# A change to a kernel

A Trainium2 kernel in Tile. Each change is traced through the code before it is run; then its result is given, and at the end why.

## The inputs

From the reference program:

~~~python
D_MODEL = 2048
BATCH = 1
SEQ = 256
DEPTH = 2
DEC_BATCH = 8
DEC_SEQ = 8
PAST_LEN = 2048
PAGE_SIZE = 128
GLA_HEADS = 4
GLA_KEY_DIM = D_MODEL // 2
GLA_VAL_DIM = D_MODEL
GLA_HEAD_K = GLA_KEY_DIM // GLA_HEADS
GLA_HEAD_V = GLA_VAL_DIM // GLA_HEADS
GLA_GATE_RANK = 16
GLA_GATE_TAU = 16.0
GLA_CHUNK = 64
GLA_IN_WIDTH = 2 * GLA_KEY_DIM + 2 * GLA_VAL_DIM + GLA_GATE_RANK
SG_WIDTH = D_MODEL
SG_GROUPS = 8
SG_GROUP_DIM = SG_WIDTH // SG_GROUPS
SG_CHUNK = 128
D_FF = 4 * D_MODEL
N_MIXERS = 2
N_GLA = (DEPTH + 1) // 2
N_SG = DEPTH // 2
DEEPNORM_ALPHA = (2.0 * DEPTH) ** 0.25
DEEPNORM_BETA = (8.0 * DEPTH) ** -0.25
LN_EPS = 1e-5
HEAD_NORM_EPS = 1e-6
kernel_name = "gla_gmlp_hybrid_deepnorm_step"
_drawn_inputs = setup_inputs
def setup_inputs(seed: int = 0) -> dict:
    key = jax.random.key(seed)
    ks = jax.random.split(key, 24)
    nrm = lambda k, shape, s: jax.random.normal(k, shape, jnp.float32) * s
    return {
        "x_prompt": nrm(ks[0], (BATCH, SEQ, D_MODEL), 1.0),
        "x_sample": nrm(ks[1], (DEC_BATCH, DEC_SEQ, D_MODEL), 1.0),
        "state_gla": nrm(ks[2], (N_GLA, DEC_BATCH, GLA_HEADS, GLA_HEAD_K, GLA_HEAD_V), 1.0),
        "gla_w_in": nrm(ks[3], (N_GLA, D_MODEL, GLA_IN_WIDTH), D_MODEL ** -0.5),
        "gla_w_gate": nrm(ks[4], (N_GLA, GLA_GATE_RANK, GLA_KEY_DIM), GLA_GATE_RANK ** -0.5),
        "gla_b_gate": nrm(ks[5], (N_GLA, GLA_KEY_DIM), 0.1),
        "gla_norm_g": 1.0 + nrm(ks[6], (N_GLA, GLA_HEADS, GLA_HEAD_V), 0.02),
        "gla_w_out": nrm(ks[7], (N_GLA, GLA_VAL_DIM, D_MODEL), GLA_VAL_DIM ** -0.5 * DEEPNORM_BETA),
        "sg_w_in": nrm(ks[8], (N_SG, D_MODEL, 2 * SG_WIDTH), D_MODEL ** -0.5),
        "sg_b_in": nrm(ks[9], (N_SG, 2 * SG_WIDTH), 0.02),
        "sg_v_norm_g": 1.0 + nrm(ks[10], (N_SG, SG_WIDTH), 0.02),
        "sg_v_norm_b": nrm(ks[11], (N_SG, SG_WIDTH), 0.02),
        "sg_w_spatial": nrm(ks[12], (N_SG, SG_GROUPS, SG_CHUNK, SG_CHUNK), SG_CHUNK ** -0.5),
        "sg_b_spatial": 1.0 + nrm(ks[13], (N_SG, SG_GROUPS, SG_CHUNK), 0.02),
        "sg_w_out": nrm(ks[14], (N_SG, SG_WIDTH, D_MODEL), SG_WIDTH ** -0.5 * DEEPNORM_BETA),
        "mlp_w1": nrm(ks[15], (DEPTH, D_MODEL, D_FF), D_MODEL ** -0.5),
        "mlp_w2": nrm(ks[16], (DEPTH, D_FF, D_MODEL), D_FF ** -0.5 * DEEPNORM_BETA),
        "ln1_g": 1.0 + nrm(ks[17], (DEPTH, D_MODEL), 0.02),
        "ln1_b": nrm(ks[18], (DEPTH, D_MODEL), 0.02),
        "ln2_g": 1.0 + nrm(ks[19], (DEPTH, D_MODEL), 0.02),
        "ln2_b": nrm(ks[20], (DEPTH, D_MODEL), 0.02),
    }
def setup_inputs(seed=0):
    import zlib
    import numpy as np
    out = dict(_drawn_inputs(seed))
    spreads = {}
    factors = {'gla_norm_g': 22.099, 'sg_v_norm_g': 8.079, 'sg_v_norm_b': 8.262, 'sg_b_spatial': 26.13}
    for name, (base, spread) in spreads.items():
        noise = np.random.default_rng([zlib.crc32(name.encode()), seed]).standard_normal(out[name].shape)
        drawn = base * np.exp(spread * noise) if base else spread * noise
        out[name] = __import__('jax').numpy.asarray(drawn.astype(out[name].dtype))
    for name, factor in factors.items():
        out[name] = (out[name] * factor).astype(out[name].dtype)
    return out
~~~

## The kernel

This version passes the check below.

~~~python
from contextlib import ExitStack
import concourse.bass as bass
import concourse.tile as tile
from concourse import mybir
from concourse._compat import with_exitstack
from concourse.masks import make_identity
F32 = mybir.dt.float32
F32R = mybir.dt.float32r
I32 = mybir.dt.int32
AF = mybir.ActivationFunctionType
ALU = mybir.AluOpType
AX = mybir.AxisListType
P = 128
D = 2048
KT = D // P
TP = 256
DB, DS = 8, 8
T = TP + DB * DS
TW = T + 2
H = 4
DK, DV = 256, 512
CH = 64
NCH = TP // CH
ALPHA = (2.0 * 2) ** 0.25
LN_EPS = 1e-5
HEAD_EPS = 1e-6
TAU = 16.0
UK = 4
UN = 256
NU = KT // UK
WARM = 9
LINE = 64
BIG = KT * T + LINE
V_BG, V_NG = 0, 8
V_L1G, V_L1B, V_L2G, V_L2B = 24, 56, 88, 120
V_SB, V_SG, V_SBB = 152, 184, 200
V_N = 216
class Ring:
    def __init__(self, pool, tag):
        self.pool, self.tag, self.gap = pool, tag, False
    def part(self, p, name):
        t = self.pool.tile([P, UK, UN], F32R, tag=p + self.tag, name=name)
        if not self.gap:
            self.pool.tile([P, LINE // 4], F32, tag="gap", name=name + "_gap", bufs=1)
            self.gap = True
        return t
class Side:
    def __init__(self, steps, units):
        self.steps, self.units = list(steps), units
    def __call__(self):
        n = -(-len(self.steps) // max(self.units, 1))
        self.units -= 1
        for _ in range(n):
            self.steps.pop(0)()
    def flush(self):
        while self.steps:
            self.steps.pop(0)()
@with_exitstack
def step_kernel(ctx: ExitStack, tc: tile.TileContext, A):
    nc = tc.nc
    uid = [0]
    def nm(s):
        uid[0] += 1
        return f"{s}_{uid[0]}"
    cp = ctx.enter_context(tc.tile_pool(name="cp", bufs=1))
    big = ctx.enter_context(tc.tile_pool(name="big", bufs=1))
    wraw = ctx.enter_context(tc.tile_pool(name="wraw", bufs=3))
    wa = ctx.enter_context(tc.tile_pool(name="wa", bufs=4))
    mm = ctx.enter_context(tc.tile_pool(name="mm", bufs=4, space=bass.MemoryType.PSUM))
    gls = ExitStack()
    gl = gls.enter_context(tc.tile_pool(name="gl", bufs=4, space=bass.MemoryType.PSUM))
    mx = None
    rings = [Ring(wa, "a")]
    turn = [0]
    banks = [0]
    units = [0]
    def mmtile(n=T):
        if mx is not None:
            banks[0] = (banks[0] + 1) % 6
        return (mx if banks[0] > 3 else mm).tile([P, n], F32, tag="mm", name=nm("mm"), padded_shape=[P, 512])
    def gltile(n=512):
        return gl.tile([P, n], F32, tag="gl", name=nm("gl"), padded_shape=[P, 512])
    vec = cp.tile([P, V_N], F32, tag="vec", name="vec")
    nc.gpsimd.dma_start(vec[:], A["vec"])
    ident = cp.tile([P, P], F32, tag="ident", name="ident")
    make_identity(nc, ident[:])
    ones = cp.tile([P, P], F32, tag="ones", name="ones")
    nc.vector.memset(ones[:], 1.0)
    ones_r = cp.tile([P, P], F32R, tag="ones_r", name="ones_r")
    nc.vector.memset(ones_r[:].bitcast(F32), 1.0)
    eps_l = cp.tile([P, 1], F32, tag="epsl", name="eps_l")
    nc.vector.memset(eps_l[:], LN_EPS)
    eps_h = cp.tile([P, 1], F32, tag="epsh", name="eps_h")
    nc.vector.memset(eps_h[:], HEAD_EPS)
    cp.tile([P, LINE - 8], F32, tag="fill", name="fill")
    def col(c):
        return vec[:, c : c + 1]
    def unit(w, row0, q, col0, ring):
        raw = wraw.tile([P, UK, UN], F32, tag="raw", name=nm("raw"))
        src = w[row0 // (UK * P) + q, col0 // UN]
        hi = ring.part("h", nm("wh"))
        lo = ring.part("l", nm("wl"))
        units[0] += 1
        step = 2 if units[0] <= 2 else UK
        for k in range(0, UK, step):
            nc.sync.dma_start(raw[:, k : k + step, :], src[:, k : k + step, :])
        step = 1 if units[0] == 1 else step
        for k in range(0, UK, step):
            ks = slice(k, k + step)
            if units[0] == 1:
                before_unit(k)
            nc.scalar.copy(hi[:, ks, :], raw[:, ks, :])
            nc.vector.tensor_sub(lo[:, ks, :], raw[:, ks, :], hi[:, ks, :].bitcast(F32))
        return hi, lo
    def warm_up():
        ps = gltile(P)
        for _ in range(WARM):
            nc.tensor.matmul(ps[:], ones[:], ones[:], start=True, stop=True)
    def next_ring():
        turn[0] += 1
        return rings[turn[0] % len(rings)]
    def mm3(ps, wh, wl, kk, n, rh, rl, k, c0, cn, first, last):
        s = slice(n * P, (n + 1) * P)
        x_h, x_l = rh[:, k, c0 : c0 + cn], rl[:, k, c0 : c0 + cn]
        nc.tensor.matmul(ps, wl[:, kk, s], x_h, start=first, stop=False)
        nc.tensor.matmul(ps, wh[:, kk, s], x_l, start=False, stop=False)
        nc.tensor.matmul(ps, wh[:, kk, s], x_h, start=False, stop=last)
    def group(w, row0, cols, rh, rl, evict, side=None, width=T, before=None):
        ps = [mmtile(width) for _ in range(2 * len(cols))]
        for q in range(NU):
            if before is not None:
                before(q)
            for i, c in enumerate(cols):
                wh, wl = unit(w, row0, q, c, next_ring())
                for n in range(2):
                    for kk in range(UK):
                        k = q * UK + kk
                        mm3(ps[2 * i + n][:], wh, wl, kk, n, rh, rl, k, 0, width, k == 0, k == KT - 1)
                if side is not None:
                    side()
        for n in range(2 * len(cols)):
            evict(n, ps[n])
    def rsqrt(out, src, scale, eps, eps_t, pool):
        w = pool.tile([P, T], F32, tag="nw", name=nm("nw"), bufs=1)
        y = pool.tile([P, T], F32, tag="ny", name=nm("ny"), bufs=1)
        nc.scalar.activation(y[:], src, AF.Abs_reciprocal_sqrt, bias=eps_t[:], scale=scale)
        nc.vector.tensor_scalar(w[:], src, -0.5 * scale, -0.5 * eps, op0=ALU.mult, op1=ALU.add)
        nc.vector.tensor_mul(w[:], w[:], y[:])
        nc.vector.tensor_mul(w[:], w[:], y[:])
        nc.vector.scalar_tensor_tensor(out, w[:], 1.5, y[:], op0=ALU.add, op1=ALU.mult)
    lp = l2 = z = None
    w_in = A["gla_w_in"]
    C_Q, C_K, C_V, C_R = 0, H * DK, 2 * H * DK, 2 * H * DK + H * DV
    def bigtile(tag, dt, name, width=T):
        t = (lp if tag == "b1" else big).tile([P, BIG], dt, tag=tag, name=nm(name))
        start = LINE // 2 if width == T else 0
        return t[:, start : start + KT * width].rearrange("p (k t) -> p k t", t=width)
    def parts(pair, name, width=T):
        return bigtile(pair + "0", F32R, name + "h", width), bigtile(pair + "1", F32R, name + "l", width)
    xh, xl = parts("a", "x")
    o_all = bigtile("b0", F32, "o_all")
    gst = ExitStack()
    gp = gst.enter_context(tc.tile_pool(name="gp", bufs=1))
    g2 = gst.enter_context(tc.tile_pool(name="g2", bufs=2))
    g3 = gst.enter_context(tc.tile_pool(name="g3", bufs=4))
    xT = A["xT"].rearrange("(k p) t -> p k t", p=P)
    def x_in(q):
        raws = []
        for k in range(4 * q, 4 * q + 4, 2):
            raw = g3.tile([P, 2, DV], F32, tag="st", name=nm("xr"))
            (nc.sync if q else nc.scalar).dma_start(raw[:, :, 0:T], xT[:, k : k + 2, :])
            raws.append(raw)
        return raws
    def x_parts(ks, xr):
        nc.scalar.copy(xh[:, ks, 0:T], xr)
        nc.vector.tensor_sub(xl[:, ks, 0:T], xr, xh[:, ks, 0:T].bitcast(F32))
    def load_x(q):
        for i, raw in enumerate(x_in(q)):
            x_parts(slice(4 * q + 2 * i, 4 * q + 2 * i + 2), raw[:, :, 0:T])
    first_x = x_in(0)
    def before_unit(k):
        x_parts(slice(k, k + 1), first_x[k // 2][:, k % 2 : k % 2 + 1, 0:T])
    smask = gp.tile([P, T], F32, tag="smask", name="smask")
    nc.vector.memset(smask[:], 1.0)
    nc.vector.memset(smask[:, 0:TP:CH], 0.0)
    nc.vector.memset(smask[:, TP:T:DS], 0.0)
    W0, W1 = TP, TP - P
    mf = gp.tile([P, DV], F32, tag="kip", name="mf")[:, 0 : W0 + W1]
    nc.gpsimd.memset(mf, 1.0)
    for c0, w in ((0, W0), (W0, W1)):
        nc.gpsimd.affine_select(out=mf[:, c0 : c0 + w], in_=mf[:, c0 : c0 + w], compare_op=ALU.is_ge, fill=0.0,
                                base=0, pattern=[[1, w]], channel_multiplier=-1)
    mask_p = gp.tile([P, W0 + W1], I32, tag="maskp", name="mask_p")
    nc.vector.tensor_copy(mask_p[:], mf)
    ms2 = []
    for c in range(2):
        m = gp.tile([P, 4, DS], F32, tag=f"ms{c}", name=f"ms{c}")
        nc.gpsimd.memset(m[:], 1.0)
        nc.gpsimd.affine_select(out=m[:], in_=m[:], compare_op=ALU.is_ge, fill=0.0, base=-DS * c,
                                pattern=[[-32, 4], [0, DS]], channel_multiplier=1)
        nc.gpsimd.affine_select(out=m[:], in_=m[:], compare_op=ALU.is_ge, fill=0.0, base=DS * c,
                                pattern=[[32, 4], [1, DS]], channel_multiplier=-1)
        ms2.append(m)
    nc.vector.tensor_add(ms2[0][:], ms2[0][:], ms2[1][:])
    mask_s = gp.tile([P, 4, DS], I32, tag="masks", name="mask_s")
    nc.vector.tensor_copy(mask_s[:], ms2[0][:])
    scp = gp.tile([P, W0 + W1], F32, tag="scp", name="scp")
    nc.gpsimd.memset(scp[:], 0.0)
    scs = gp.tile([P, 2, 32], F32, tag="scs", name="scs")
    nc.gpsimd.memset(scs[:], 0.0)
    scst = gp.tile([P, 2, P], F32R, tag="scst", name="scst")
    nc.gpsimd.memset(scst[:].bitcast(F32), 0.0)
    QW = P + DS
    qm = gp.tile([P, 2, DB * QW], F32R, tag="qm", name="qm")
    nc.gpsimd.memset(qm[:].bitcast(F32), 0.0)
    fac = gp.tile([P, 2, 9], F32, tag="fac", name="fac")
    nc.vector.memset(fac[:], 1.0)
    kz = gp.tile([P, 4, 2, 2, P], F32R, tag="kz", name="kz")
    nc.gpsimd.memset(kz[:].bitcast(F32), 0.0)
    glow = gp.tile([96, T], F32R, tag="glow", name="glow")
    wgr = gp.tile([P, 2, TP], F32, tag="sq", name="wgr")[:, 0, :].rearrange("p (k n) -> p k n", n=16)
    wg2 = gp.tile([96, H * DK], F32R, tag="wg2", name="wg2")
    def load_gates():
        nc.sync.dma_start(wgr, A["gla_w_low"])
        wgr2 = gp.tile([P, 4, DV], F32, tag="vtp", name="wgr2")[:].rearrange("p a b -> p (a b)")[:, 0 : H * DK]
        for i in range(6):
            nc.sync.dma_start(wgr2[16 * i : 16 * (i + 1), :], A["gla_w_gate"])
        nc.scalar.copy(wg2[:], wgr2[0:96])
        nc.vector.tensor_sub(wg2[64:96, :], wgr2[64:96], wg2[64:96, :].bitcast(F32))
    def low_gate():
        wgp = []
        for i in range(2):
            t = g3.tile([P, 2, DV], F32R, tag="st", name=nm("wgp"))
            v = t[:].rearrange("p a (b c) -> p (a b) c", c=P)
            nc.vector.memset(t[:].bitcast(F32), 0.0)
            ks = slice(8 * i, 8 * i + 8)
            v3 = v[:, :, 0:96].rearrange("p k (c h n) -> p k c h n", c=3, h=2)
            w3 = wgr[:, ks, :].unsqueeze(2).to_broadcast([P, 8, 3, 16])
            nc.scalar.copy(v3[:, :, :, 0, :], w3)
            nc.vector.tensor_sub(v3[:, :, :, 1, :], w3, v3[:, :, :, 0, :].bitcast(F32))
            wgp.append(v)
        ps = gltile(T)
        for k in range(KT):
            lhs = wgp[k // 8][:, k % 8, :]
            nc.tensor.matmul(ps[:], lhs, xl[:, k, 0:T], start=(k == 0), stop=False)
            nc.tensor.matmul(ps[:], lhs, xh[:, k, 0:T], start=False, stop=(k == KT - 1))
        nc.scalar.copy(glow[:], ps[0:96, :])
        nc.vector.tensor_sub(glow[32:64, :], ps[32:64, :], glow[32:64, :].bitcast(F32))
    S0 = A["state"]
    SO = A["o_state_s"]
    def bc4(ap):
        return ap.rearrange("p (b o t) -> p b o t", b=DB, o=1)
    def pairs(t):
        return t[:].rearrange("p (a v f) -> p a v f", a=2, v=2)
    def chunks(ap):
        return ap.rearrange("p (n w) -> p n w", w=CH)
    def gather(dst, blk, q, queue=nc.gpsimd):
        n = blk.shape[1] // P
        src = blk.rearrange("p (n q f) -> p n q f", q=4, f=32)
        out = dst.rearrange("p (n i f) -> p n i f", i=4, f=32)
        for i in range(4):
            queue.dma_start(out[32 * q : 32 * (q + 1), :, i, :], src[32 * i : 32 * (i + 1), :, q, :])
    class Head:
        def __init__(hd, h):
            hd.h = h
            hd.eb, hd.ei, hd.ee = {}, {}, {}
        def tiles(hd):
            hd.qd = gp.tile([P, 2, T], F32, tag="qd", name=nm("qd"))
            hd.qx = gp.tile([P, 2, 5 * CH], F32, tag="qx", name=nm("qx"))
            hd.kip = gp.tile([P, 2, TP], F32, tag="kip", name=nm("kip"))
            hd.kte = gp.tile([P, 2, T], F32, tag="kte", name=nm("kte"))
            hd.kis = gp.tile([P, 2, DB, 4, DS], F32, tag="kis", name=nm("kis"))
            hd.ktp = gp.tile([P, 2, 2, P], F32, tag="ktp", name=nm("ktp"))
            hd.va = gp.tile([P, 2, 2, 2, 2, P], F32, tag="vtp", name=nm("va"))
        def vt_prompt(hd, vt, blk):
            return hd.va[:, vt // 2, 0, vt % 2, blk, :]
        def v_prompt(hd, blk):
            return hd.va[:, :, 0, :, blk, :]
        def v_sample(hd, g):
            return hd.va[:, :, 1, :, g, :].bitcast(F32R)
        def gate_logits(hd):
            hd.dec = g2.tile([P, 2, NCH + DB], F32, tag="dec", name=nm("dec"))
            for kt in range(2):
                hd.eb[kt] = g2.tile([P, T], F32, tag="eb", name=nm("eb"))
                hd.ei[kt] = g2.tile([P, T], F32, tag="ei", name=nm("ei"))
                f = 2 * hd.h + kt
                ps = gltile(T)
                nc.tensor.matmul(ps[:], wg2[:, f * P : (f + 1) * P], glow[:], start=True, stop=True)
                nc.scalar.activation(hd.eb[kt][:], ps[:], AF.Abs, bias=col(V_BG + f))
                nc.vector.tensor_scalar(hd.ei[kt][:], ps[:], col(V_BG + f), 0.0, op0=ALU.add, op1=ALU.min)
            for kt in range(2):
                nc.scalar.activation(hd.eb[kt][:], hd.eb[kt][:], AF.Exp, scale=-1.0)
        def gate_sums(hd):
            for kt in range(2):
                b = g = hd.eb[kt]
                mn = hd.ei[kt]
                hd.ee[kt] = ee = g2.tile([P, T], F32, tag="ee", name=nm("ee"))
                nc.scalar.activation(g[:], g[:], AF.Ln, bias=1.0)
                nc.vector.tensor_sub(mn[:], mn[:], g[:])
                nc.vector.tensor_tensor_scan(b[:], smask[:], mn[:], 0.0, op0=ALU.mult, op1=ALU.add)
                for c0, n, w in ((0, NCH, CH), (TP, DB, DS)):
                    v = b[:, c0 : c0 + n * w].rearrange("p (n w) -> p n w", w=w)
                    nc.vector.tensor_sub(
                        ee[:, c0 : c0 + n * w].rearrange("p (n w) -> p n w", w=w),
                        v[:, :, w - 1 : w].to_broadcast([P, n, w]),
                        v,
                    )
        def gate_decays(hd):
            for kt in range(2):
                eb, ei, ee = hd.eb[kt], hd.ei[kt], hd.ee[kt]
                nc.scalar.activation(ei[:], eb[:], AF.Exp, scale=-1.0 / TAU)
                nc.scalar.activation(eb[:], eb[:], AF.Exp, scale=1.0 / TAU)
                nc.scalar.activation(ee[:], ee[:], AF.Exp, scale=1.0 / TAU)
                nc.vector.tensor_copy(hd.dec[:, kt, 0:NCH], eb[:, CH - 1 : TP : CH])
                nc.vector.tensor_copy(hd.dec[:, kt, NCH:], eb[:, TP + DS - 1 : T : DS])
            hd.factors()
        def factors(hd):
            d1, d2, d3 = (hd.dec[:, :, c : c + 1] for c in (1, 2, 3))
            nc.vector.tensor_copy(fac[:, :, 1:2], d1)
            nc.vector.tensor_mul(fac[:, :, 2:3], d1, d2)
            nc.vector.tensor_copy(fac[:, :, 4:5], d2)
            nc.vector.tensor_copy(fac[:, :, 7:8], d3)
            nc.vector.tensor_mul(fac[:, :, 6:7], d2, d3)
            nc.vector.tensor_mul(fac[:, :, 5:6], fac[:, :, 2:3], d3)
        def blocks(hd, pool, tag):
            return pool.tile([P, 4, TP], F32, tag=tag, name=nm("blk"))
        def ev_k(hd, kt, ps):
            ei, ee = hd.ei[kt], hd.ee[kt]
            kte = hd.kte[:, kt, :]
            nc.vector.tensor_mul(kte, ps[:], ee[:])
            nc.vector.tensor_mul(hd.kip[:, kt, :], ps[:, 0:TP], ei[:, 0:TP])
            nc.vector.tensor_mul(
                hd.kis[:, kt],
                bc4(ps[:, TP:T]).to_broadcast([P, DB, 4, DS]),
                bc4(ei[:, TP:T]).to_broadcast([P, DB, 4, DS]),
            )
            kend = g2.tile([P, TP], F32, tag="vfm", name=nm("kend"), bufs=1)
            nc.vector.tensor_mul(chunks(kend[:]), chunks(kte[:, 0:TP]),
                                 fac[:, kt, 5:9].unsqueeze(2).to_broadcast([P, NCH, CH]))
            kst = g2.tile([P, DB, 4, DS], F32, tag="vst", name=nm("kst"))
            two = [P, DB, 2, DS]
            hi = kst[:, :, 0:2, :]
            nc.scalar.copy(hi.bitcast(F32R), bc4(kte[:, TP:T]).to_broadcast(two))
            nc.vector.tensor_sub(kst[:, :, 2:4, :], bc4(kte[:, TP:T]).to_broadcast(two), hi)
            if kt == 0:
                hd.kb = hd.blocks(gp, "blk")
            nc.vector.transpose(hd.kb[:, kt, :], kend[:])
            nc.vector.transpose(hd.kb[:, 2 + kt, :], kst[:].rearrange("p b c t -> p (b c t)"))
            if kt == 1:
                for q in range(4):
                    hd.gather_kz(q)
        def gather_kz(hd, q):
            kb = hd.kb[:].rearrange("p a b -> p (a b)")
            gather(kz[:, q].bitcast(F32).rearrange("p k b f -> p (k b f)"), kb[:, 2 * TP :], q, nc.gpsimd)
        def gather_k(hd, q):
            kb = hd.kb[:].rearrange("p a b -> p (a b)")
            gather(hd.ktp[:].rearrange("p k b f -> p (k b f)"), kb[:, 0 : 2 * TP], q, nc.sync if hd.h == H - 1 else nc.gpsimd)
        def ev_q(hd, kt, ps):
            qd = hd.qd[:, kt, :]
            nc.vector.scalar_tensor_tensor(qd, ps[:], DK ** -0.5, hd.eb[kt][:], op0=ALU.mult, op1=ALU.mult)
            qx = chunks(hd.qx[:, kt, :])
            for c0, n in ((0, 3), (3, 2)):
                nc.vector.tensor_mul(qx[:, c0 : c0 + n, :], chunks(qd[:, (NCH - n) * CH : TP]),
                                     fac[:, kt, c0 : c0 + n].unsqueeze(2).to_broadcast([P, n, CH]))
            qs = qd[:, TP:T].rearrange("p (b t) -> p b t", t=DS)
            qv = qm[:, kt, :].rearrange("p (b w) -> p b w", w=QW)
            nc.scalar.copy(qv[:, :, 0:DS], qs)
            nc.vector.tensor_sub(qv[:, :, DB * DS : DB * DS + DS], qs, qv[:, :, 0:DS].bitcast(F32))
        def ev_v(hd, vt, ps):
            if vt % 2 == 0:
                hd.vb[vt // 2] = hd.blocks(*((g3, "st") if vt else (gp, "blk")))
            vb = hd.vb[vt // 2]
            nc.vector.transpose(vb[:, vt % 2, :], ps[:, 0:TP])
            vst = g2.tile([P, DB, 4, DS], F32, tag="vst", name=nm("vst"))
            two = [P, DB, 2, DS]
            hi = vst[:, :, 0::2, :]
            nc.scalar.copy(hi.bitcast(F32R), bc4(ps[:, TP:T]).to_broadcast(two))
            nc.vector.tensor_sub(vst[:, :, 1::2, :], bc4(ps[:, TP:T]).to_broadcast(two), hi)
            hd.vst.append(vst)
            if vt % 2:
                for v in range(2):
                    nc.vector.transpose(vb[:, 2 + v, :], hd.vst.pop(0)[:].rearrange("p b c t -> p (b c t)"))
        def gather_v(hd, i):
            for q in range(4):
                gather(hd.va[:, i].rearrange("p c v b f -> p (c v b f)"),
                          hd.vb[i][:].rearrange("p a b -> p (a b)"), q)
        def project_kq(hd, side):
            h = hd.h
            def ev(n, ps):
                if n == 0:
                    side.flush()
                (hd.ev_k if n < 2 else hd.ev_q)(n % 2, ps)
            group(w_in, 0, (C_K + h * DK, C_Q + h * DK), xh, xl, ev, side)
        def project_v(hd, side):
            c = C_V + hd.h * DV
            hd.vb, hd.vst = {}, []
            def ev(n, ps):
                if n == 2:
                    if hd.h:
                        side.flush()
                    hd.tiles()
                    hd.gather_v(0)
                hd.ev_v(n, ps)
                if n == 3:
                    hd.gather_v(1)
            if hd.h == 0:
                group(w_in, 0, (c, c + UN), xh, xl, ev, side)
            else:
                for v0 in (0, 2):
                    group(w_in, 0, (c + v0 * P,), xh, xl, lambda n, ps, v0=v0: ev(v0 + n, ps), side)
        def project_r(hd, side):
            hd.sr = []
            def ev(n, ps):
                sr = g2.tile([P, T], F32, tag="sr", name=nm("sr"), bufs=4)
                nc.scalar.activation(sr[:], ps[:], AF.Silu)
                hd.sr.append(sr)
            for v0 in (0, 2):
                group(w_in, 0, (C_R + hd.h * DV + v0 * P,), xh, xl, ev, side)
        def weigh(hd):
            for n in range(4):
                f = 4 * hd.h + n
                o = o_all[:, f, 0:T]
                nc.vector.scalar_tensor_tensor(o, o, col(V_NG + f), hd.sr[n][:], op0=ALU.mult, op1=ALU.mult)
        def finish(hd):
            for n in range(4):
                o = o_all[:, 4 * hd.h + n, 0:T]
                nc.vector.tensor_mul(o, o, hd.rs[:])
        def prompt_scores(hd):
            pc = gltile(W0 + W1)
            for kt in range(2):
                for c in range(NCH):
                    rows = slice((c % 2) * CH, (c % 2 + 1) * CH)
                    d0 = c * CH if c < 2 else W0 + (c - 2) * CH
                    nc.tensor.matmul(pc[rows, d0 : d0 + CH], hd.kip[:, kt, c * CH : (c + 1) * CH],
                                     hd.qd[:, kt, c * CH : (c + 1) * CH], start=(kt == 0 and c < 2),
                                     stop=(kt == 1 and c == NCH - 1))
                    if c < NCH - 1:
                        w = (NCH - 1 - c) * CH
                        rhs = hd.qd[:, kt, TP - CH : TP] if c == 2 else hd.qx[:, kt, 3 * CH * c : 3 * CH * c + w]
                        nc.tensor.matmul(pc[rows, d0 + CH : d0 + CH + w], hd.kte[:, kt, c * CH : (c + 1) * CH], rhs,
                                         start=False, stop=(kt == 1 and c == 2))
            for r0, a, b in ((0, 0, W0 + W1), (CH, CH, W0), (CH, W0 + CH, W0 + W1)):
                rows = slice(r0, r0 + CH)
                nc.vector.copy_predicated(scp[rows, a:b], mask_p[rows, a:b], pc[rows, a:b])
        def prompt_o(hd, i):
            h = hd.h
            if i == 0:
                hd.s1 = gp.tile([P, T], F32, tag="s1", name=nm("s1"))
            s1 = hd.s1
            po = gltile()
            pv = po[:].rearrange("p (v t) -> p v t", t=TP)
            for v in range(2):
                vt = 2 * i + v
                nc.tensor.matmul(pv[:, v, :], hd.vt_prompt(vt, 0), scp[:, 0:W0], start=(v == 0), stop=False)
                nc.tensor.matmul(pv[:, v, P:TP], hd.vt_prompt(vt, 1), scp[:, W0:], start=False, stop=(v == 1))
            nc.scalar.copy(o_all[:, 4 * h + 2 * i : 4 * h + 2 * i + 2, 0:TP], pv)
            sq = gp.tile([P, 2, TP], F32, tag="sq", name=nm("sq"))
            nc.scalar.activation(sq[:], pv, AF.Square)
            if i == 0:
                nc.vector.tensor_add(s1[:, 0:TP], sq[:, 0, :], sq[:, 1, :])
            else:
                for v in range(2):
                    nc.vector.tensor_add(s1[:, 0:TP], s1[:, 0:TP], sq[:, v, :])
        def prompt_state(hd, kt):
            if kt == 0:
                hd.S = g3.tile([P, 2, DV], F32, tag="st", name=nm("S"))
            pu = gltile()
            for blk in range(2):
                nc.tensor.matmul(pairs(pu), hd.ktp[:, kt, blk, :], hd.v_prompt(blk),
                                 start=(blk == 0), stop=(blk == 1))
            nc.scalar.copy(hd.S[:, kt, :], pu[:])
            if kt == 1:
                nc.gpsimd.dma_start(A["o_state_p"][hd.h].rearrange("(k p) v -> p k v", p=P), hd.S[:])
        def sample_scores(hd):
            hd.st = {}
            hd.load(0)
            hd.load(1)
            for g in range(2):
                pc = gltile(32)
                for kt in range(2):
                    ki = hd.kis[:, kt].rearrange("p b c t -> p (b c t)")
                    nc.tensor.matmul(pc[:], ki[:, g * P : (g + 1) * P],
                                     hd.qd[:, kt, TP + 32 * g : TP + 32 * (g + 1)], start=(kt == 0), stop=(kt == 1))
                nc.vector.copy_predicated(scs[:, g, :], mask_s[:].rearrange("p a b -> p (a b)"), pc[:])
                hi = scst[:, g, 32 * g : 32 * (g + 1)]
                nc.scalar.copy(hi, scs[:, g, :])
                nc.vector.tensor_sub(scst[:, g, 64 + 32 * g : 64 + 32 * (g + 1)], scs[:, g, :], hi.bitcast(F32))
        def load(hd, b):
            hd.st[b] = g3.tile([P, 2, DV], F32, tag="st", name=nm("st"))
            nc.sync.dma_start(hd.st[b][:], S0[b, hd.h].rearrange("(k p) v -> p k v", p=P))
        def sample_first(hd):
            hd.po = gltile()
            for g in range(2):
                nc.tensor.matmul(pairs(hd.po), scst[:, g, :], hd.v_sample(g), start=(g == 0), stop=False)
        def sample_step(hd, b, kt):
            g, i = b // 4, b % 4
            if kt == 0 and b + 2 < DB:
                hd.load(b + 2)
            st, po = hd.st[b], hd.po
            sth = g2.tile([P, DV], F32R, tag="sth", name=nm("sth"))
            stl = g2.tile([P, DV], F32R, tag="stl", name=nm("stl"))
            nc.scalar.copy(sth[:], st[:, kt, :])
            nc.vector.tensor_sub(stl[:], st[:, kt, :], sth[:].bitcast(F32))
            for part in (stl, sth):
                nc.tensor.matmul(po[:], qm[:, kt, b * P : (b + 1) * P], part[:], start=False,
                                 stop=(b == DB - 1 and kt == 1 and part is sth))
            pu = gltile()
            nc.tensor.matmul(pairs(pu), kz[:, i, kt, g, :], hd.v_sample(g), start=True, stop=True)
            nc.vector.scalar_tensor_tensor(st[:, kt, :], st[:, kt, :], hd.dec[:, kt, NCH + b : NCH + b + 1],
                                           pu[:], op0=ALU.mult, op1=ALU.add)
            if kt == 1:
                nc.gpsimd.dma_start(SO[b, hd.h].rearrange("(k p) v -> p k v", p=P), st[:])
        def sample_o(hd):
            h, s1 = hd.h, hd.s1
            os_ = gp.tile([P, DV], F32, tag="sq", name=nm("os"))
            nc.scalar.copy(os_[:], hd.po[:])
            pt = gltile()
            for vt in range(4):
                nc.tensor.transpose(pt[:, vt * P : (vt + 1) * P], os_[:, vt * P : (vt + 1) * P], ident[:])
            pv = pt[:].rearrange("p (v c t) -> p v c t", v=4, c=2)
            o_s = o_all[:, 4 * h : 4 * h + 4, TP:T]
            nc.scalar.copy(o_s, pv[:, :, 0, :])
            nc.vector.tensor_add(o_s, o_s, pv[:, :, 1, :])
            sq = g2.tile([P, 4, DB * DS], F32, tag="vfm", name=nm("sq"), bufs=1)
            nc.scalar.activation(sq[:], o_s, AF.Square)
            nc.vector.tensor_reduce(s1[:, TP:T], sq[:].rearrange("p v t -> p t v"), axis=AX.X, op=ALU.add)
            pr = gltile(T)
            nc.tensor.matmul(pr[:], ones[:], s1[:], start=True, stop=True)
            hd.rs = gp.tile([P, T], F32, tag="rs", name=nm("rs"))
            rsqrt(hd.rs[:], pr[:], 1.0 / DV, HEAD_EPS, eps_h, gp)
        def steps(hd):
            yield hd.sample_scores
            yield hd.prompt_scores
            yield hd.sample_first
            sample = [lambda b=b, kt=kt: hd.sample_step(b, kt) for b in range(DB) for kt in range(2)]
            prompt = {0: lambda: hd.prompt_o(0), 2: lambda: hd.prompt_o(1),
                      12: lambda: hd.prompt_state(0), 14: lambda: hd.prompt_state(1)}
            for i, x in enumerate(sample):
                if i in prompt:
                    yield prompt[i]
                yield (lambda x=x, q=i - 4: (hd.gather_k(q), x())) if 0 <= i - 4 < 4 else x
            yield hd.sample_o
            yield hd.weigh
            yield hd.finish
    hds = [Head(h) for h in range(H)]
    warm_up()
    for h, hd in enumerate(hds):
        gates = [hd.gate_logits, hd.gate_sums, hd.gate_decays]
        if h == 0:
            side = Side([lambda: None, lambda: load_x(1), lambda: None, lambda: load_x(2), lambda: load_gates(),
                         lambda: load_x(3), low_gate, *gates], 4 * NU)
            hd.project_v(side)
            hd.project_kq(side)
        else:
            hd.project_v(side)
            hd.project_kq(Side(gates, 2 * NU))
        side = Side(hd.steps(), 2 * NU + (2 * NU if h < H - 1 else 2))
        hd.project_r(side)
    oh, ol = parts("a", "o")
    def split_o(ks):
        for k in ks:
            nc.scalar.copy(oh[:, k, 0:T], o_all[:, k, 0:T])
            nc.vector.tensor_sub(ol[:, k, 0:T], o_all[:, k, 0:T], oh[:, k, 0:T].bitcast(F32))
    def second_half():
        nonlocal lp, l2, z, gl, mx
        side.flush()
        split_o(range(4 * (H - 1), 4 * H))
        gst.close()
        gls.close()
        gl = ctx.enter_context(tc.tile_pool(name="gs", bufs=2, space=bass.MemoryType.PSUM))
        mx = ctx.enter_context(tc.tile_pool(name="mx", bufs=2, space=bass.MemoryType.PSUM))
        banks[0] = 3
        lp = ctx.enter_context(tc.tile_pool(name="lp", bufs=1))
        l2 = ctx.enter_context(tc.tile_pool(name="l2", bufs=2))
        wb = ctx.enter_context(tc.tile_pool(name="wb", bufs=4))
        rings.append(Ring(wb, "b"))
        wb.tile([P, LINE // 4], F32, tag="fill", name="fill_b", bufs=1)
        z = lp.tile([P, KT, T], F32, tag="z", name="z")
        lp.tile([P, 3 * LINE // 4], F32, tag="fill", name="fill_l")
        for q in range(2):
            nc.gpsimd.dma_start(z[:, 8 * q : 8 * q + 8, :], xT[:, 8 * q : 8 * q + 8, :])
    class Norm:
        def __init__(self, src, vg, vb, raw=None, last=False):
            self.src, self.vg, self.vb, self.last = src, vg, vb, last
            self.A = lp.tile([P, T], F32, tag="stA", name=nm("stA"))
            self.Q = lp.tile([P, T], F32, tag="stQ", name=nm("stQ"))
            self.c = lp.tile([P, T], F32, tag="stc", name=nm("stc"))
            self.raw = None
            if raw is not None:
                self.raw = gh, gl_ = parts(raw, "dg", TW)
            if raw is not None and not last:
                for j, v in enumerate((vg, vb)):
                    one = slice(T + j, T + j + 1)
                    full = vec[:, v : v + KT].unsqueeze(2)
                    nc.scalar.copy(gh[:, :, one], full)
                    nc.vector.tensor_sub(gl_[:, :, one], full, gh[:, :, one].bitcast(F32))
        def square(self, j):
            s = l2.tile([P, T], F32, tag="s", name=nm("s"))
            nc.scalar.activation(s[:], self.src[:, j, 0:T], AF.Square)
            return s
        def total(self, x):
            hi = l2.tile([P, T], F32R, tag="r", name=nm("hi"))
            lo = l2.tile([P, T], F32R, tag="f", name=nm("lo"))
            nc.scalar.copy(hi[:], x)
            nc.vector.tensor_sub(lo[:], x, hi[:].bitcast(F32))
            p = gltile(T)
            nc.tensor.matmul(p[:], ones_r[:], lo[:], start=True, stop=False)
            nc.tensor.matmul(p[:], ones_r[:], hi[:], start=False, stop=not self.last)
            return p
        def take(self, j):
            A_, Q_, d = self.A[:], self.Q[:], self.src[:, j, 0:T]
            s = self.square(j) if j else None
            if j == 0:
                nc.scalar.copy(A_, d)
                nc.scalar.activation(Q_, d, AF.Square)
            elif j < KT - 2 or not self.last:
                nc.vector.tensor_add(A_, A_, d)
                nc.vector.tensor_add(Q_, Q_, s[:])
            if j == KT - (3 if self.last else 1):
                self.pA, self.pQ = self.total(A_), self.total(Q_)
            if j >= KT - 2 and self.last:
                nc.tensor.matmul(self.pA[:], ones[:], d, start=False, stop=(j == KT - 1))
                nc.tensor.matmul(self.pQ[:], ones[:], s[:], start=False, stop=(j == KT - 1))
            if self.raw is not None:
                gh, gl_ = self.raw[0][:, j, 0:T], self.raw[1][:, j, 0:T]
                g = 1.0 if self.last else col(self.vg + j)
                nc.scalar.activation(gh, d, AF.Identity, scale=g)
                nc.vector.scalar_tensor_tensor(gl_, d, g, gh.bitcast(F32), op0=ALU.mult, op1=ALU.subtract)
        def add(self, j):
            h_ = KT // 2
            if j == 0:
                return
            if j == 1:
                nc.vector.tensor_add(self.A[:], self.src[:, 0, 0:T], self.src[:, 1, 0:T])
            elif j < h_ - 1:
                nc.vector.tensor_add(self.A[:], self.A[:], self.src[:, j, 0:T])
            elif j >= h_:
                self.take(j)
            else:
                a = l2.tile([P, T], F32R, tag="r", name=nm("a"))
                nc.vector.tensor_add(a[:], self.A[:], self.src[:, j, 0:T])
                p = gltile(T)
                nc.tensor.matmul(p[:], ones_r[:], a[:], start=True, stop=True)
                nc.scalar.activation(self.c[:], p[:], AF.Copy, scale=1.0 / (h_ * P))
                for i in range(h_):
                    nc.vector.tensor_sub(self.src[:, i, 0:T], self.src[:, i, 0:T], self.c[:])
                    self.take(i)
        def close(self, between=lambda: None):
            m2 = l2.tile([P, T], F32, tag="m2", name=nm("m2"), bufs=1)
            self.nd = lp.tile([P, T], F32, tag="nd", name=nm("nd"))
            self.rstd = lp.tile([P, T], F32, tag="rstd", name=nm("rstd"))
            nc.scalar.activation(m2[:], self.pA[:], AF.Square, scale=1.0 / D)
            nc.scalar.activation(self.nd[:], self.pA[:], AF.Copy, scale=-1.0 / D)
            nc.vector.scalar_tensor_tensor(m2[:], self.pQ[:], 1.0 / D, m2[:], op0=ALU.mult, op1=ALU.subtract)
            between()
            rsqrt(self.rstd[:], m2[:], 1.0, LN_EPS, eps_l, l2)
        def apply(self, j, yh=None, yl=None):
            y = self.src[:, j, 0:T]
            t = l2.tile([P, T], F32, tag="t", name=nm("t"), bufs=3)
            nc.vector.tensor_add(t[:], self.nd[:], y)
            nc.vector.scalar_tensor_tensor(t[:], t[:], col(self.vg + j), self.rstd[:], op0=ALU.mult, op1=ALU.mult)
            if yh is not None:
                nc.scalar.activation(yh[:, j, 0:T], t[:], AF.Identity, bias=col(self.vb + j))
            nc.scalar.activation(y, t[:], AF.Identity, bias=col(self.vb + j))
            if yh is not None:
                nc.vector.tensor_sub(yl[:, j, 0:T], y, yh[:, j, 0:T].bitcast(F32))
        def correct(self, ps):
            wgb = l2.tile([P, 2], F32, tag="wgb", name=nm("wgb"), bufs=4)
            nc.scalar.copy(wgb[:], ps[:, T:TW])
            t = l2.tile([P, T], F32, tag="t", name=nm("t"), bufs=3)
            nc.vector.scalar_tensor_tensor(t[:], self.nd[:], wgb[:, 0:1], ps[:, 0:T], op0=ALU.mult, op1=ALU.add)
            nc.vector.tensor_mul(t[:], t[:], self.rstd[:])
            return t, wgb[:, 1:2]
    def gemm(w, row0, col0, rh, rl, evict, quad=False, side=None, before=None, before_last=None):
        i = 0
        while i < D // UN:
            n2 = 2 if quad and i == 0 else 1
            group(w, row0, [col0 + (i + m) * UN for m in range(n2)], rh, rl,
                  lambda n, ps, i=i: evict(2 * i + n, ps), side, before=before if i == 0 else before_last if i == D // UN - 1 else None)
            i += n2
    def gemm_of(norm, out, w, col0, evict_raw, evict):
        yh, yl = parts(out, "y")
        norm.close()
        side = Side([lambda j=j: norm.apply(j, yh, yl) for j in range(KT)], 3 * NU)
        group(w, 0, (col0, col0 + UN), *norm.raw, evict_raw, side, width=TW)
        side.flush()
        for i in range(2, D // UN):
            group(w, 0, (col0 + i * UN,), yh, yl, lambda n, ps, i=i: evict(2 * i + n, ps))
        return yh, yl
    def residual_gemm(w, rh, rl, row0, scale, vg, vb, raw, quad=False, side=None, before=None, last=False):
        norm = None
        def evict(j, ps):
            nonlocal norm
            if j == 0:
                norm = Norm(z, vg, vb, raw, last)
            zj = z[:, j, :]
            if j < KT // 2:
                nc.vector.scalar_tensor_tensor(zj, zj, scale, ps[:], op0=ALU.mult, op1=ALU.add)
            else:
                nc.vector.tensor_add(zj, zj, ps[:])
            norm.add(j)
            if j == KT // 2 - 1:
                for i in range(KT // 2, KT):
                    zi = z[:, i, :]
                    nc.vector.scalar_tensor_tensor(zi, zi, scale, norm.c[:], op0=ALU.mult, op1=ALU.subtract)
        gemm(w, row0, 0, rh, rl, evict, quad, side, before)
        return norm
    def mlp(i, norm, y_in, h_in, vg, vb, raw, last=False):
        w1, w2 = A["mlp_w1"][i], A["mlp_w2"][i]
        NC_ = 4
        for c in range(NC_):
            hs = []
            def sq_relu(j, x, r):
                if not hs:
                    hs.extend(parts(h_in, "h"))
                hh, hl = hs
                f = l2.tile([P, T], F32, tag="f", name=nm("f"))
                nc.vector.scalar_tensor_tensor(f[:], x, 0.0, r[:], op0=ALU.max, op1=ALU.mult)
                nc.scalar.copy(hh[:, j, 0:T], f[:])
                nc.vector.tensor_sub(hl[:, j, 0:T], f[:], hh[:, j, 0:T].bitcast(F32))
            def evict(j, ps):
                r = l2.tile([P, T], F32, tag="r", name=nm("r"))
                nc.scalar.activation(r[:], ps[:], AF.Relu)
                sq_relu(j, ps[:], r)
            def evict_raw(j, ps):
                t, wb_ = norm.correct(ps)
                r = l2.tile([P, T], F32, tag="r", name=nm("r"))
                nc.scalar.activation(r[:], t[:], AF.Relu, bias=wb_)
                sq_relu(j, r[:], r)
            if c == 0:
                yh, yl = gemm_of(norm, y_in, w1, 0, evict_raw, evict)
            else:
                gemm(w1, 0, c * D, yh, yl, evict)
            if c < NC_ - 1:
                def evz(j, ps, s=ALPHA if c == 0 else 1.0):
                    nc.vector.scalar_tensor_tensor(z[:, j, :], z[:, j, :], s, ps[:], op0=ALU.mult, op1=ALU.add)
                gemm(w2, c * D, 0, *hs, evz)
            else:
                return residual_gemm(w2, *hs, c * D, 1.0, vg, vb, raw, last=last)
    def before(q):
        if q == NU - 1:
            second_half()
        else:
            split_o(range(UK * q, UK * (q + 1)))
    norm = residual_gemm(A["gla_w_out"], oh, ol, 0, ALPHA, V_L1G, V_L1B, "b", quad=True,
                         side=side, before=before)
    norm = mlp(0, norm, "a", "b", V_L2G, V_L2B, "a")
    nv = v = wsT = bb = wss = u_st = vb = None
    def spatial():
        nonlocal wsT, bb, wss, u_st, vb
        bs = bigtile("a1", F32, "bsp", TW).rearrange("p k t -> p (k t)")
        wsT = bs[:, 0 : 8 * P].rearrange("p (g t) -> p g t", g=8)
        bb = bs[:, 8 * P : 16 * P].rearrange("p (g t) -> p g t", g=8)
        wss = bs[:, 16 * P : 20 * P].rearrange("p (g t) -> p g t", g=8)
        u_st = bs[:, 20 * P : 20 * P + 5 * T].rearrange("p (g t) -> p g t", g=5)
        vb = bs[:, 20 * P + 5 * T : 26 * P + 5 * T].rearrange("p (j t) -> p j t", j=2)
        nc.gpsimd.dma_start(wsT, A["sg_wT"])
        nc.gpsimd.affine_select(out=wsT, in_=wsT, compare_op=ALU.is_ge, fill=0.0, base=0,
                                pattern=[[0, 8], [1, P]], channel_multiplier=-1)
        nc.gpsimd.dma_start(bb, A["sg_bs"].partition_broadcast(P))
        nc.vector.memset(wss, 0.0)
        for b in range(DB):
            nc.gpsimd.dma_start(wss[DS * b : DS * (b + 1), :, DS * b : DS * (b + 1)],
                                A["sg_wT"][0:DS, :, 0:DS])
        nc.gpsimd.affine_select(out=wss, in_=wss, compare_op=ALU.is_ge, fill=0.0, base=0,
                                pattern=[[0, 8], [1, 64]], channel_multiplier=-1)
    def put_v(j, x, bias):
        nonlocal v, nv
        if j == 0:
            v = bigtile("a0", F32, "v")
            nv = Norm(v, V_SG, V_SBB)
        vj = v[:, j, 0:T]
        nc.scalar.activation(vj, x, AF.Gelu, bias=bias)
        if j >= KT // 2:
            nc.vector.tensor_sub(vj, vj, nv.c[:])
        nv.add(j)
        if j == 3:
            spatial()
    def ev_v_raw(j, ps):
        t, wb_ = norm.correct(ps)
        bias = l2.tile([P, 1], F32, tag="bias", name=nm("bias"))
        nc.vector.tensor_add(bias[:], wb_, col(V_SB + KT + j))
        put_v(j, t[:], bias[:])
    yh, yl = gemm_of(norm, "b", A["sg_w_in"], D, ev_v_raw, lambda j, ps: put_v(j, ps[:], col(V_SB + KT + j)))
    nv.close()
    oV = A["o_vT"].rearrange("(k p) t -> p k t", p=P)
    nc.vector.memset(vb[:, :, T:], 0.0)
    vts = {}
    MOVED = (2, 6, 10, 14)
    def mix2(j0):
        for j in range(j0, j0 + 2):
            nv.apply(j)
            if j0 in MOVED:
                nc.vector.transpose(vb[:, j - j0, 0:T], v[:, j, 0:T])
        nc.gpsimd.dma_start(oV[:, j0 : j0 + 2, :], v[:, j0 : j0 + 2, TP:T])
        vts[j0] = l2.tile([P, 6, P], F32, tag="vt", name=nm("vt"))
        if j0 in MOVED:
            for q in range(4):
                gather(vts[j0][:].rearrange("p n f -> p (n f)"), vb.rearrange("p j t -> p (j t)"), q)
    def by_pe(j):
        pt = gltile(3 * P)
        nc.vector.memset(pt[64:P, 2 * P :], 0.0)
        for i in range(3):
            c = slice(i * P, min((i + 1) * P, T))
            nc.tensor.transpose(pt[0 : c.stop - c.start, i * P : (i + 1) * P], v[:, j, c], ident[:])
        nc.scalar.copy(vts[j - j % 2][:, 3 * (j % 2) : 3 * (j % 2) + 3, :], pt[:].rearrange("p (b f) -> p b f", f=P))
    def mix(j):
        g = j // 2
        if j - j % 2 not in MOVED:
            by_pe(j)
        vt = vts[j // 2 * 2][:, 3 * (j % 2) : 3 * (j % 2) + 3, :]
        pm = gltile(T)
        for blk in range(2):
            nc.tensor.matmul(pm[:, blk * P : (blk + 1) * P], vt[:, blk, :], wsT[:, g, :], start=True, stop=True)
        nc.tensor.matmul(pm[:, TP:T], vt[:, 2, :], wss[:, g, :], start=True, stop=True)
        return pm, g
    def mixed(j, pm, g):
        for blk in range(2):
            nc.vector.tensor_add(v[:, j, blk * P : (blk + 1) * P], pm[:, blk * P : (blk + 1) * P], bb[:, g, :])
        nc.vector.tensor_add(
            v[:, j, TP:T].rearrange("p (b t) -> p b t", t=DS),
            pm[:, TP:T].rearrange("p (b t) -> p b t", t=DS),
            bb[:, g : g + 1, 0:DS].to_broadcast([P, DB, DS]),
        )
    def ev_u(j, ps):
        u = u_st[:, j % 5, :]
        nc.scalar.activation(u, ps[:], AF.Gelu, bias=col(V_SB + j))
        nc.vector.tensor_mul(v[:, j, 0:T], v[:, j, 0:T], u)
    steps = []
    for step in "n0 n2 m0 m1 n4 n6 m2 m3 m4 m5 n8 n10 m6 m7 m8 m9 n12 n14 m10 m11 m12 m13 m14 m15".split():
        j = int(step[1:])
        steps.append((lambda j=j: mix2(j)) if step[0] == "n" else lambda j=j: mixed(j, *mix(j)))
    side = Side(steps, 6 * NU)
    ph, pl = yh, yl
    def split_p(ks):
        for k in ks:
            nc.scalar.copy(ph[:, k, 0:T], v[:, k, 0:T])
            nc.vector.tensor_sub(pl[:, k, 0:T], v[:, k, 0:T], ph[:, k, 0:T].bitcast(F32))
    def before_last(q):
        if q:
            split_p(range(UK * (q - 1), UK * q))
    gemm(A["sg_w_in"], 0, 0, yh, yl, ev_u, side=side, before_last=before_last)
    split_p(range(UK * (NU - 1), KT))
    norm = residual_gemm(A["sg_w_out"], ph, pl, 0, ALPHA, V_L1G + KT, V_L1B + KT, "a", quad=True)
    norm = mlp(1, norm, "b", "a", V_L2G + KT, V_L2B + KT, "b", last=True)
    on_pool = (5, 9)
    dh, dl = norm.raw
    ps = {}
    t_pool = l2.tile([P, T], F32, tag="s", name="t_pool")
    ident_r = l2.tile([P, P], F32R, tag="s", name="ident_r")
    nc.gpsimd.tensor_copy(ident_r[:], ident[:])
    def put_d(j):
        ps[j] = mmtile()
        nc.tensor.matmul(ps[j][:], ident_r[:], dl[:, j, 0:T], start=True, stop=False)
        nc.tensor.matmul(ps[j][:], ident_r[:], dh[:, j, 0:T], start=False, stop=False)
    on_pe = [j for j in range(KT) if j not in on_pool]
    nh = l2.tile([P, T], F32R, tag="r", name="nh")
    nl = l2.tile([P, T], F32R, tag="f", name="nl")
    def split_mean():
        nc.scalar.copy(nh[:], norm.nd[:])
        nc.vector.tensor_sub(nl[:], norm.nd[:], nh[:].bitcast(F32))
    norm.close(split_mean)
    for j in on_pe[:6]:
        put_d(j)
    oT = A["o_yT"].rearrange("(k p) t -> p k t", p=P)
    m_pool = l2.tile([P, T], F32, tag="vt", name="m_pool")
    nc.gpsimd.tensor_mul(m_pool[:], norm.nd[:], norm.rstd[:])
    for j in range(KT):
        y, g, b = z[:, j, :], col(norm.vg + j), col(norm.vb + j)
        if j in on_pool:
            nc.gpsimd.tensor_mul(t_pool[:], y, norm.rstd[:])
            nc.gpsimd.tensor_add(t_pool[:], t_pool[:], m_pool[:])
            nc.gpsimd.tensor_scalar(y, t_pool[:], g, b, op0=ALU.mult, op1=ALU.add)
        else:
            if j not in ps:
                put_d(j)
            t = l2.tile([P, T], F32, tag="t", name=nm("t"), bufs=3)
            nc.tensor.matmul(ps[j][:], ident_r[:], nl[:], start=False, stop=False)
            nc.tensor.matmul(ps[j][:], ident_r[:], nh[:], start=False, stop=True)
            nc.vector.scalar_tensor_tensor(t[:], ps[j][:], g, norm.rstd[:], op0=ALU.mult, op1=ALU.mult)
            nc.scalar.activation(y, t[:], AF.Identity, bias=b)
        if j < 2:
            nc.sync.dma_start(oT[:, j, :], z[:, j, :])
        elif j % 2 == 1:
            nc.sync.dma_start(oT[:, j - 1 : j + 1, :], z[:, j - 1 : j + 1, :])
def kernel(**inputs):
    import numpy as np
    import concourse.bacc as _bacc
    import concourse.tile as _tile
    from concourse.bass_utils import run_bass_kernel_spmd as _run
    I = {k: np.asarray(v) for k, v in inputs.items()}
    def cols(*vs):
        return np.concatenate([v.reshape(-1, P) for v in vs], axis=0)
    vec = cols(I["gla_b_gate"][0], I["gla_norm_g"][0], I["ln1_g"], I["ln1_b"], I["ln2_g"], I["ln2_b"],
               I["sg_b_in"][0], I["sg_v_norm_g"][0], I["sg_v_norm_b"][0])
    x = np.concatenate([I["x_prompt"].reshape(TP, D), I["x_sample"].reshape(DB * DS, D)], axis=0)
    def by_units(w):
        *n, r, c = w.shape
        w = w.reshape(*n, r // (UK * P), UK, P, c // UN, UN)
        i = len(n)
        return w.transpose(*range(i), i, i + 3, i + 2, i + 1, i + 4)
    w_in, n_in = I["gla_w_in"][0], I["gla_w_in"].shape[2] - I["gla_w_gate"].shape[1]
    arrays = {
        "vec": vec.T,
        "xT": x.T,
        "state": I["state_gla"][0],
        "gla_w_in": by_units(w_in[:, :n_in]),
        "gla_w_low": w_in[:, n_in:].reshape(KT, P, -1).transpose(1, 0, 2),
        "gla_w_gate": I["gla_w_gate"][0],
        "gla_w_out": by_units(I["gla_w_out"][0]),
        "sg_w_in": by_units(I["sg_w_in"][0]),
        "sg_wT": I["sg_w_spatial"][0].transpose(2, 0, 1),
        "sg_bs": I["sg_b_spatial"][0],
        "sg_w_out": by_units(I["sg_w_out"][0]),
        "mlp_w1": by_units(I["mlp_w1"]),
        "mlp_w2": by_units(I["mlp_w2"]),
    }
    arrays = {k: np.ascontiguousarray(a) for k, a in arrays.items()}
    outs = {
        "o_yT": (D, T),
        "o_state_p": (H, DK, DV),
        "o_state_s": (DB, H, DK, DV),
        "o_vT": (D, DB * DS),
    }
    nc = _bacc.Bacc("TRN2", target_bir_lowering=False, num_devices=1)
    A = {k: nc.dram_tensor(k, a.shape, F32, kind="ExternalInput").ap() for k, a in arrays.items()}
    A.update({k: nc.dram_tensor(k, s, F32, kind="ExternalOutput").ap() for k, s in outs.items()})
    with _tile.TileContext(nc, schedule_with_timeline_sim=True) as tc:
        step_kernel(tc, A)
    r = _run(nc, [arrays], core_ids=[0]).results[0]
    y = np.asarray(r["o_yT"]).T
    return (
        np.ascontiguousarray(y[:TP]).reshape(1, TP, D),
        np.ascontiguousarray(y[TP:]).reshape(DB, DS, D),
        np.asarray(r["o_state_p"]).reshape(1, 1, H, DK, DV),
        np.asarray(r["o_state_s"]).reshape(1, DB, H, DK, DV),
        np.ascontiguousarray(np.asarray(r["o_vT"]).T).reshape(1, DB, DS, D),
    )
~~~

## The check

Each version is built for the chip and then run in the instruction-level simulator with its race detector on. The run must end, and the outputs must be finite and agree with the reference within bounds. A version can fail by a data race, a semaphore race, a deadlock, NaN or inf, wrong values, a read of memory that it has not written, or a refusal by the build. The simulator fills memory that was never written with NaN and refuses most reads of bytes that still belong to an earlier tile. Tile gives a tile its slot at its first write; tiles of one tag take their slots in the order in which the code first writes them, while other ready work may be reordered; a deadlock over slots is found when the kernel is built.

## Change 1, to the kernel above

~~~diff
--- before.py
+++ after.py
@@ -786,7 +786,7 @@
     oV = A["o_vT"].rearrange("(k p) t -> p k t", p=P)
     nc.vector.memset(vb[:, :, T:], 0.0)
     vts = {}
-    MOVED = (2, 6, 10, 14)
+    MOVED = (2, 6, 8, 10, 12, 14)
     def mix2(j0):
         for j in range(j0, j0 + 2):
             nv.apply(j)
@@ -827,7 +827,7 @@
         nc.scalar.activation(u, ps[:], AF.Gelu, bias=col(V_SB + j))
         nc.vector.tensor_mul(v[:, j, 0:T], v[:, j, 0:T], u)
     steps = []
-    for step in "n0 n2 m0 m1 n4 n6 m2 m3 m4 m5 n8 n10 m6 m7 m8 m9 n12 n14 m10 m11 m12 m13 m14 m15".split():
+    for step in "n0 n2 m0 m1 n4 n6 m4 m5 m2 m3 n8 m6 m7 n10 m8 m9 n12 m10 m11 n14 m12 m13 m14 m15".split():
         j = int(step[1:])
         steps.append((lambda j=j: mix2(j)) if step[0] == "n" else lambda j=j: mixed(j, *mix(j)))
     side = Side(steps, 6 * NU)
~~~

### Trace

1. The diff.
- Hunk 1: `MOVED` gains 8 and 12. Pairs 8 and 12 now go by `nc.vector.transpose` into `vb` and `gather` into `vts[j0]`, not by `by_pe`. It touches `vb`, tag "vt" of `l2`, and the "gl" PSUM tag.
- Hunk 2: the step list is reordered. m4 m5 now precede m2 m3; n10, n12 and n14 move relative to the mixes. It touches the order of first writes in "vt" and "gl", and the order of `mixed(j, ...)` against `ev_u(j, ...)`.

2. Hunk 1, `vb`. Is `vb` overwritten while a gather still reads it? It is one pair wide, and now 6, 8, 10, 12 and 14 use it in turn. The transposes into `vb[:, j - j0, 0:T]` and the gathers reading `vb` are accesses to the same tracked tile, so each later transpose waits for the earlier gathers. The tail `vb[:, :, T:]` is zeroed once by `nc.vector.memset(vb[:, :, T:], 0.0)`, and no transpose writes past T, so it stays valid for the new pairs. T = 320 is ten blocks of 32, and the tail gives 384 = 3 × 128, as `vts` expects. This costs time only.

3. Hunk 1, who writes `vts[8]` and `vts[12]`? `mix2` gathers all four `q` for them, and `mix` skips `by_pe` through `if j - j % 2 not in MOVED`. Each is filled before m8 or m12. Closed.

4. Hunk 2, slots of "vt". `vts[j0] = l2.tile([P, 6, P], F32, tag="vt", ...)` names no `bufs`, and `l2` has `bufs=2`: two slots. A moved pair takes its slot at its gather in n; an unmoved pair (0 and 4) at the `nc.scalar.copy` of `by_pe` in m. Old order by hand: n2 takes slot 0; m0 takes slot 1, freed after m1; n6 takes slot 1; m2 and m3 free slot 0; m4 takes slot 0. It moves on.

5. New order by hand: n2 gives `vts[2]` slot 0. m0 gives `vts[0]` slot 1, freed after m1's matmuls. n4 writes nothing to "vt". n6 gives `vts[6]` slot 1. m4 calls `by_pe(4)`, whose copy is the first write of `vts[4]` and needs a slot. Slot 0 holds `vts[2]`, whose last readers are the matmuls of m2 and m3. Slot 1 holds `vts[6]`, read by m6 and m7. All four come later in the list.

6. Can the scheduler run m2 and m3 ahead, as other ready work? Their matmuls write `pm = gltile(T)`, and `gl` is now pool "gs" with `bufs=2`. The first writes in tag "gl" come in code order: m4's `pt`, m4's `pm`, m5's `pt`, m5's `pm`, then m2's `pm`. m4's `pm` is first written by `nc.tensor.matmul(... vt[:, blk, :], wsT ...)`, which reads `vts[4]`, and that copy has no slot. So m2's `pm` cannot get its slot before m4's, m4's waits for `vts[4]`, and `vts[4]` waits for m2 and m3. In addition m4's `pt` keeps its bank until the blocked copy reads it. The cycle closes on every schedule.

7. Could `vts[6]` free slot 1 instead? m6 and m7 also need "gl" tiles that follow m4's `pm`. The same cycle holds.

8. Hunk 2, rest of the list. "vt" in order, supposing the block away: n8 would follow m2 m3, n10 would follow m6 m7, n12 would follow m8 m9, and n14 would follow m10 m11, so at most two later pairs live at once. No further block there.

9. Evictions. The list still has 24 steps against `Side(steps, 6 * NU)` = 24, one per unit, four per group. Group 1 ends after steps 5 to 8, which are now n4 n6 m4 m5. Its `ev_u(2)` and `ev_u(3)` then do `nc.vector.tensor_mul(v[:, j, 0:T], v[:, j, 0:T], u)` before `mixed(2)` and `mixed(3)`, which rewrite `v[:, j]` with `pm` plus `bb`. The factor u would be lost for columns 2 and 3, giving wrong values. Group 2 needs m4 m5, done; group 3 needs m6 m7, done; group 4 needs m8 m9, done; group 5 needs m10 m11, done. So only 2 and 3 are hit.

10. Weighing. Two faults stand. The lost u in columns 2 and 3 would show only in a run that ends. The slot cycle `vts[4]` → m2/m3 → "gl" order → m4's `pm` → `vts[4]` is certain and is met when the kernel is built. The forecast is a deadlock over slots found at the build.

Verdict before the run: it deadlocks (chance of passing: 2 in 100).

### Result

The version deadlocked.

~~~text
DeadlockException: Deadlock detected!
Tile dgh_2376_17530 (needed by I-17532, InstTensorCopy from kernel.py::595) is waiting for a slot of tag 'a0' of pool 'big' (bufs=1); all of that tag's slots are held by v_2059_14991.
Tile vt_2220_16150 (needed by I-16244, InstTensorCopy from kernel.py::806) is waiting for a slot of tag 'vt' of pool 'l2' (bufs=2); all of that tag's slots are held by vt_2202_16002, vt_2226_16192.
Tile wh_2362_17408 (needed by I-17411, InstTensorCopy from kernel.py::112) is waiting for a slot of tag 'hb' of pool 'wb' (bufs=4); all of that tag's slots are held by wh_2334_17128, wh_2340_17204, wh_2350_17288, wh_2356_17348.
Tile mm_2332_17126 (needed by I-17145, InstMatmult from kernel.py::125) is waiting for a slot of tag 'mm' of pool 'mm' (bufs=4); all of that tag's slots are held by mm_2278_16650, mm_2299_16845, mm_2300_16846, mm_2331_17125.
Tile wh_2365_17438 (needed by I-17441, InstTensorCopy from kernel.py::112) is waiting for a slot of tag 'ha' of pool 'wa' (bufs=4); all of that tag's slots are held by wh_2337_17166, wh_2343_17242, wh_2353_17318, wh_2359_17378.
Tile raw_2370_17497 (needed by I-17500, InstDMACopy from kernel.py::106) is waiting for a slot of tag 'raw' of pool 'wraw' (bufs=3); all of that tag's slots are held by raw_2361_17407, raw_2364_17437, raw_2367_17467.
If the tiles on a line above must be live at the same time, raise bufs= for their tag or give some of them another tag.
  line 928, in kernel: with _tile.TileContext(nc, schedule_with_timeline_sim=True) as tc:
~~~

## Trying a fix

Steps 5 and 6 found it: vt_2220_16150, waiting for its copy I-16244, is `vts[4]`; holders vt_2202_16002 and vt_2226_16192 are `vts[2]` and `vts[6]`. m2 m3 must precede m4 m5, which also cures step 9; `MOVED` and the later order stay.

~~~diff
--- before.py
+++ after.py
@@ -828,5 +828,5 @@
         nc.vector.tensor_mul(v[:, j, 0:T], v[:, j, 0:T], u)
     steps = []
-    for step in "n0 n2 m0 m1 n4 n6 m4 m5 m2 m3 n8 m6 m7 n10 m8 m9 n12 m10 m11 n14 m12 m13 m14 m15".split():
+    for step in "n0 n2 m0 m1 n4 n6 m2 m3 m4 m5 n8 m6 m7 n10 m8 m9 n12 m10 m11 n14 m12 m13 m14 m15".split():
         j = int(step[1:])
         steps.append((lambda j=j: mix2(j)) if step[0] == "n" else lambda j=j: mixed(j, *mix(j)))
~~~

m2 and m3 free the slot of `vts[2]` before `by_pe(4)` writes. Then pair 8 follows 4, 10 follows 6, 12 follows 8 and 14 follows 10, so two slots suffice. The 24 steps finish both mixes of every column pair before its `ev_u`. The remaining risk is pairs 8 and 12 sharing `vb`, where each transpose waits for earlier gathers whose slots depend only on earlier mixes. Chance of passing: 94 in 100.

The patched version passed the check.

The patch cures the fault: the build finishes and the values agree, though the patched version was not run on a chip. It gives up m4 m5 ahead of m2 m3 and keeps the new `MOVED` and the later order, which no run tested apart. A third "vt" slot could break the cycle if space allows, but would leave step 9's lost u.

## Why change 1 failed

The rule that decides the case is the check's own: tiles of one tag are first written in code order, and a tile gets its slot at its first write. A step that frees a slot of one tag must therefore not stand, in the order of another tag, behind a first write that itself waits, directly or through a slot, for the tile that has no slot yet, when no other slot of that tile's tag can come free. The message prints no "gl" line, so that link comes from the code. The original list protected these lines: m2 and m3 stood before m4.

Step 9 has its own rule: `mixed` must rewrite a column of `v` before `ev_u` multiplies it by u. The same order protected that too.

On a chip. The build stops while the instructions are being ordered, so no program exists and nothing reaches a chip.

The trace in hindsight. The forecast of a deadlock was right, and steps 5 and 6 decided it. Step 1 is false on n12: in both lists it stands between m9 and m10, so only n10 and n14 move relative to the mixes among the three it names. Step 2's list of the pairs that use `vb` leaves out pair 2. Neither slip touches the cycle.

Step 9's second fault holds on paper, counting groups from 0, but no run showed it, since the build stopped first. The patched version lacks it: m2 and m3 are its steps 7 and 8, within group 1. Step 8's order of slots from n10 on is kept in the patched version, which passed.

To carry over. When a list of steps is reordered over a tag with fewer slots than tiles, write down which step takes each slot and which frees it. Then check whether the freeing step can run ahead, or is held behind the waiting step by the first-write order of another tag, here "gl".
